# A change to a kernel

A Trainium2 kernel in Tile. Each change is traced through the code before it is run; then its result is given, and at the end why.

## The inputs

From the reference program:

~~~python
D_MODEL = 1024
BATCH = 1
SEQ = 1024
DEPTH = 1
CHUNK = 64
D_MIX = D_MODEL
GDN_HEADS = 4
GDN_HEAD_DIM = 128
GDN_WIDTH = GDN_HEADS * GDN_HEAD_DIM
SC_WIDTH = D_MIX - GDN_WIDTH
SC_GROUPS = 8
GDN_CONV = 4
SC_CONV = 3
D_FF = -(-8 * D_MODEL // (3 * 256)) * 256
RMS_EPS = 1e-6
L2_EPS = 1e-6
Q_OFF = 0
K_OFF = GDN_WIDTH
V_OFF = 2 * GDN_WIDTH
Z_OFF = 3 * GDN_WIDTH
A_OFF = 4 * GDN_WIDTH
BETA_OFF = A_OFF + GDN_HEADS
SCB_OFF = BETA_OFF + GDN_HEADS
SCC_OFF = SCB_OFF + SC_WIDTH
SCH_OFF = SCC_OFF + SC_WIDTH
D_IN = SCH_OFF + SC_WIDTH
kernel_name = "hybrid_gdn_shortconv_adaln_block"
_drawn_inputs = setup_inputs
def setup_inputs(seed: int = 0) -> dict:
    key = jax.random.key(seed)
    ks = jax.random.split(key, 20)
    f32 = jnp.float32
    nrm = lambda k, shape, scale: jax.random.normal(k, shape, f32) * scale
    dt = jnp.exp(jax.random.uniform(ks[8], (DEPTH, GDN_HEADS), f32, math.log(1e-3), math.log(1e-1)))
    return {
        "x": nrm(ks[0], (BATCH, SEQ, D_MODEL), 1.0),
        "c": nrm(ks[1], (BATCH, D_MODEL), 1.0),
        "w_ada": nrm(ks[2], (DEPTH, D_MODEL, 6 * D_MODEL), 0.5 * D_MODEL ** -0.5),
        "b_ada": nrm(ks[3], (DEPTH, 6 * D_MODEL), 0.02),
        "norm1_w": 1.0 + nrm(ks[4], (DEPTH, D_MODEL), 0.02),
        "w_in": nrm(ks[5], (DEPTH, D_MODEL, D_IN), D_MODEL ** -0.5),
        "conv_qkv_w": nrm(ks[6], (DEPTH, GDN_CONV, 3 * GDN_WIDTH), GDN_CONV ** -0.5),
        "A_log": jnp.log(jax.random.uniform(ks[7], (DEPTH, GDN_HEADS), f32, 1.0, 16.0)),
        "dt_bias": dt + jnp.log(-jnp.expm1(-dt)),
        "gdn_norm_w": 1.0 + nrm(ks[9], (DEPTH, GDN_HEAD_DIM), 0.02),
        "conv_short_w": nrm(ks[10], (DEPTH, SC_CONV, SC_WIDTH), SC_CONV ** -0.5),
        "w_out": nrm(ks[11], (DEPTH, D_MIX, D_MODEL), D_MIX ** -0.5),
        "norm2_w": 1.0 + nrm(ks[12], (DEPTH, D_MODEL), 0.02),
        "w_gate": nrm(ks[13], (DEPTH, D_MODEL, D_FF), D_MODEL ** -0.5),
        "w_up": nrm(ks[14], (DEPTH, D_MODEL, D_FF), D_MODEL ** -0.5),
        "w_down": nrm(ks[15], (DEPTH, D_FF, D_MODEL), D_FF ** -0.5),
        "norm_f_w": 1.0 + nrm(ks[16], (D_MODEL,), 0.02),
    }
def setup_inputs(seed=0):
    import zlib
    import numpy as np
    out = dict(_drawn_inputs(seed))
    spreads = {}
    factors = {'norm1_w': 5.691, 'gdn_norm_w': 64.0, 'norm2_w': 53.549, 'norm_f_w': 8.744}
    for name, (base, spread) in spreads.items():
        noise = np.random.default_rng([zlib.crc32(name.encode()), seed]).standard_normal(out[name].shape)
        drawn = base * np.exp(spread * noise) if base else spread * noise
        out[name] = __import__('jax').numpy.asarray(drawn.astype(out[name].dtype))
    for name, factor in factors.items():
        out[name] = (out[name] * factor).astype(out[name].dtype)
    return out
~~~

## The kernel

This version passes the check below. Parts that the changes do not touch are left out, as marked.

~~~python
import threading
from contextlib import ExitStack
import concourse.bass as bass
import concourse.tile as tile
from concourse import mybir
from concourse.masks import make_identity
from concourse._compat import with_exitstack
F32 = mybir.dt.float32
F32R = mybir.dt.float32r
BF16 = mybir.dt.bfloat16
AF = mybir.ActivationFunctionType
ALU = mybir.AluOpType
PSUM = bass.MemoryType.PSUM
DRAM = bass.MemoryType.DRAM
P = 128
# ... lines 16 to 20 left out
HT = 512
NF = 22
# ... lines 23 to 34 left out
HOLD = dict(pe=0.0, dve=0.12, act=0.12, sp=0.0, pool=0.0)
# ... lines 36 to 43 left out
A_IX = {n: i for i, n in enumerate(("A11", "A12", "S2", "S1", "S4", "S3", "A22"))}
# ... lines 45 to 66 left out
):
# ... lines 68 to 84 left out
    PE, DVE, ACT, POOL, SP = (Ordered(n, e) for n, e in (
        ("pe", nc.tensor), ("dve", nc.vector), ("act", nc.scalar), ("pool", nc.gpsimd), ("sp", nc.sync)))
# ... lines 87 to 92 left out
    def nm(s):
        n_id[0] += 1
        return f"{s}_{n_id[0]}"
# ... lines 96 to 98 left out
    cst = ctx.enter_context(tc.tile_pool(name="cst", bufs=1))
    hp_ = ctx.enter_context(tc.tile_pool(name="hp", bufs=1))
    wst = ctx.enter_context(tc.tile_pool(name="wst", bufs=1))
    psp = ctx.enter_context(tc.tile_pool(name="psp", bufs=1, space=PSUM))
    drp = ctx.enter_context(tc.tile_pool(name="drp", bufs=1, space=DRAM))
# ... lines 104 to 123 left out
    am_scr = drp.tile([NF // 2, 7, P, HT], F32, name="am_scr", tag="am_scr")
# ... lines 125 to 127 left out
    ones_r = cst.tile([P, P], F32R, name="ones", tag="ones")
    ones = ones_r.bitcast(F32)
# ... lines 130 to 132 left out
    warm = cst.tile([P, 1], F32, name="warm", tag="warm")
# ... lines 134 to 143 left out
        return wst.tile(list(shape), dtype, name=nm(tag), tag=f"{tag}{i % n}", bufs=1)
    def raw_t(shape=(P, HT), dtype=F32):
# ... lines 146 to 157 left out
    def dma(out, in_):
        SP.dma_start(out=out, in_=in_)
# ... lines 160 to 195 left out
        for _ in range(n):
# ... lines 197 to 212 left out
    def norm_rs(t, pool, tag, jt="junk", rs=None):
# ... lines 214 to 219 left out
        p1 = rsqrt_pow(rs, st[:, 1:2], 1)
# ... lines 221 to 223 left out
    for i, t in enumerate(x0):
        rs, sq, p0, p1 = norm_rs(t, sp, "n1")
# ... lines 226 to 236 left out
    accs = {m: psp.tile([P, HT], F32, name=nm("acc"), tag=f"b{i}") for i, m in enumerate(heads01)}
# ... lines 238 to 242 left out
        def tile(self, pool, shape, dtype, name, need=()):
            if self.sim.cur is not None:
                self.sim.request(["slot", self, need])
            t0, i = self.slots.pop(0)
            t = pool.tile(list(shape), dtype, name=nm(name), tag=f"{self.tag}{i}", bufs=1)
            self.sim.own(t, self, i, t0)
            return t
        def take(self, ids):
            self.slots = [s for s in self.slots if s[1] not in ids]
    class Sim:
# ... lines 253 to 334 left out
                busy = 0.15 + (0.1 if hasattr(k.get("scale"), "tensor") else 0.0) + big * 0.0007 + (0.19 if "accum_out" in k else 0.0)
# ... lines 336 to 355 left out
        def ready(self, eng, outs, ins):
            t = 0.0
            for w, aps in ((True, outs), (False, ins)):
                for ap in aps:
                    name, p0, p1, f0, f1, dram = self.region(ap)
# ... lines 361 to 366 left out
        def record(self, eng, outs, ins, end, read_end):
            for w, aps in ((False, ins), (True, outs)):
                for ap in aps:
                    name, p0, p1, f0, f1, dram = self.region(ap)
# ... lines 371 to 378 left out
        def either(self, ways):
            req = ["op", [[e, self.cost(e, op, a, k), None] for e, op, _, a, k in ways], 0]
            self.request(req)
            eng, _, call, a, k = ways[req[2]]
# ... lines 383 to 391 left out
        def data_time(self, aps):
            t = 0.0
            for ap in aps:
                name, p0, p1, f0, f1, _ = self.region(ap)
# ... lines 396 to 421 left out
        def run(self):
            while True:
# ... lines 424 to 444 left out
                _, t, _, way, task = min((c_ for c_ in cand if c_[3][0] == eng and c_[1] <= t0 + HOLD.get(eng, 0.0)), key=lambda c_: c_[:3])
# ... lines 446 to 479 left out
    for t, at in [(x0[0], 7.9), (x0[1], 9.4), (x0[2], 11.1), (x0[3], 12.3)] + [(cols_a, 5.0), (nb1, 9.7), (c_act, 4.0), (c_bc, 7.2)]:
        sim.acc[t.tensor.name] = [[0, P, 0, 1 << 30, at, True, None]]
# ... lines 482 to 487 left out
    GP = {t: sim.res(t, 4) for t in ("at", "L", "WQ", "egl", "kt", "Tt", "bk", "nq", "bv")}
# ... lines 489 to 492 left out
    def gt(tag, shape=(P, 4, P), dtype=F32):
        return GP[tag].tile(gp, list(shape), dtype, tag)
    def raw(shape=(P, HT), dtype=F32):
        return raws.tile(wst, list(shape), dtype, "raw")
    free = sim.free
    def ecopy(dst, src):
        sim.either([("act", "copy", nc.scalar.copy, (dst, src), {}), ("dve", "tensor_copy", nc.vector.tensor_copy, (dst, src), {})])
    def escale(dst, src, col):
        sim.either([("act", "activation", nc.scalar.activation, (dst, src, AF.Copy), dict(scale=col)),
                    ("dve", "tensor_scalar", nc.vector.tensor_scalar, (dst, src, col, None, ALU.mult), {})])
    def esplit(src, hi, lo):
        ecopy(hi, src)
        DVE.tensor_tensor(lo, src, hi.bitcast(F32), ALU.subtract)
# ... lines 506 to 523 left out
    def sums0():
        cb = c_bc.rearrange("p a b c -> p (a b c)")
        for k in range(KB):
# ... lines 527 to 529 left out
            for s_, col in ((1, s1c), (0, b1c)):
                r = mods[:, 2 * k + s_:2 * k + s_ + 1]
                DVE.scalar_tensor_tensor(t[:, s_], t[:, s_], 1.0, cb, ALU.mult, ALU.mult, accum_out=r)
                if s_:
                    ACT.activation(s1c[:, k:k + 1], r, AF.Identity, bias=nb1[:, k:k + 1], scale=n1c[:, k:k + 1])
# ... lines 535 to 550 left out
    def h_make(k, h, ps, first=None):
        hf = hfs.tile(sp, [P, HT], F32, "hf")
        ACT.activation(h[:, 0, :], ps, AF.Identity, bias=b1c[:, k:k + 1], scale=s1c[:, k:k + 1])
        if first is not None:
            first[k] = h
        if first and k:
            ACT.activation(hf, ps, AF.Identity, bias=b1c[:, k:k + 1], scale=s1c[:, k:k + 1])
        else:
            sim.either([("act", "activation", nc.scalar.activation, (hf, ps, AF.Identity), dict(bias=b1c[:, k:k + 1], scale=s1c[:, k:k + 1])),
                        ("dve", "tensor_scalar", nc.vector.tensor_scalar, (hf, ps, s1c[:, k:k + 1], b1c[:, k:k + 1], ALU.mult, ALU.add), {})])
        free(ps)
        DVE.tensor_tensor(h[:, 1, :], hf, h[:, 0, :].bitcast(F32), ALU.subtract)
        free(hf)
    def wsplit0():
        for k in range(KB):
# ... lines 566 to 570 left out
            DVE.tensor_tensor(u[:, 1, :], wr[k], u[:, 0, :].bitcast(F32), ALU.subtract)
            free(wr[k])
            whl[k] = u
    def acc0():
        for _ in range(HEAT[2]):
            mm(heat[:, 0:P], ones, ident)
        for k in range(KB):
# ... lines 578 to 581 left out
            for wi, xi, m in ways:
# ... lines 583 to 588 left out
                if k == KB - 1 and xi == 1:
                    done.add(("acc", m))
            free(whl[k])
    def evac_qkv(ps, m, hf):
# ... lines 593 to 607 left out
        if a == 2:
            vT[hd, hf] = vts.tile(b1p, [P, HT], F32, "vT")
            ACT.activation(vT[hd, hf], cv, AF.Silu)
        else:
            ACT.activation(qkT[hd, hf][:, 1 - a, :], cv, AF.Silu)
        free(cv)
        done.add(("qkv"[a], hd, hf))
    def setup():
# ... lines 616 to 625 left out
        DVE.tensor_tensor(wab[:, :, 8:16], wabr, wab[:, :, 0:8].bitcast(F32), ALU.subtract)
        free(wabr)
        done.add("wab")
    def first_evac(m):
        sim.wait(lambda: "cols_b" in done and "b1" in done and ("acc", m) in done)
        evac_qkv(accs[m], m, 0)
    def ab_phase(hf):
# ... lines 633 to 663 left out
        ACT.activation(eb, ab[:, :, 4:8], AF.Exp, scale=-1.0)
# ... lines 665 to 691 left out
        DVE.tensor_tensor(g_lo, flat(G), g_hi.bitcast(F32), ALU.subtract)
        dlt = sm("dlt")
        DVE.tensor_tensor(flat(dlt), pg[:, 16:32], flat(G), ALU.subtract)
# ... lines 695 to 700 left out
    def h1_load():
# ... lines 702 to 712 left out
        mm(ps, ones, flat(dg))
# ... lines 714 to 718 left out
    def h1_work():
        sim.wait(lambda: "x1" in done)
        while h1_left:
            k = h1_left.pop(0)
# ... lines 723 to 726 left out
            DVE.scalar_tensor_tensor(h[:, 1, :], hf, b1c[:, k:k + 1], h[:, 0, :].bitcast(F32), ALU.add, ALU.subtract)
# ... lines 728 to 772 left out
    def ev_z(h):
        def ev(ps, hf):
            zs = cvs.tile(b1p, [P, HT], F32, "zs")
            ACT.activation(zs, ps, AF.Silu)
# ... lines 777 to 797 left out
    def loader():
        sim.wait(lambda: "loads0" in done)
        while todo:
            sim.wait(lambda: any(may(kd_, hv_) for kd_, _, hv_ in todo))
            kind, i, halves = todo.pop(next(n for n, (kd_, _, hv_) in enumerate(todo) if may(kd_, hv_)))
# ... lines 803 to 814 left out
    def split_unit(it, n, r):
        u = hls.tile(wst, [P, 2, 4, P], F32R, "u")
        ecopy(u[:, 0], r)
        DVE.tensor_tensor(u[:, 1], r, u[:, 0].bitcast(F32), ALU.subtract)
# ... lines 819 to 822 left out
    def fill():
        while True:
# ... lines 825 to 827 left out
            it = items.pop(0)
            for hf in it["halves"]:
                ps = bank(dense, "acc")
                for k in range(KB):
# ... lines 832 to 835 left out
                    for n, (wi, xi) in enumerate(((0, 0), (0, 1), (1, 0))):
# ... lines 837 to 845 left out
        for m in M_ORD:
            ps = bank(dense, "o")
            us, sl = (us0, us1)[m // 4], slice(m % 4 * P, (m % 4 + 1) * P)
            for n, k in enumerate(KORD):
                sim.wait(lambda: k in us and k in Y[0])
                for j, (ui, yi) in enumerate(((0, 0), (0, 1), (1, 0))):
                    mm(ps, us[k][ui][:, sl], Y[0][k][yi], n == 0 and j == 0, n == KB - 1 and j == 2)
            sim.spawn(ev_o, PR["evac"], ps, m)
    M_ORD = (4, 5, 6, 7, 0, 1, 2, 3)
    sq_acc = []
    def ev_o(ps, m):
        sim.wait(lambda: ("x2", m) in done and "g1" in done)
# ... lines 858 to 860 left out
        if not sq_acc:
            sq_acc.append(wst.tile([P, HT], F32, name=nm("sq"), tag="aacc", bufs=1))
            ACT.activation(sq_acc[0], x_, AF.Square, scale=1.0 / 32.0)
            return
        r = raw()
        ACT.activation(r, x_, AF.Square, scale=1.0 / 32.0)
# ... lines 867 to 869 left out
    def ada():
# ... lines 871 to 873 left out
        for b in range(4):
# ... lines 875 to 884 left out
            if b == 0:
                done.add("g1")
            elif b == 1:
                DVE.tensor_tensor(db2, b2c[:, 4:8], b2c[:, 0:4], ALU.subtract)
                for a in (0, 1):
                    DVE.tensor_tensor(db3[:, a:a + 1], b2c[:, 6 + a:7 + a], b2c[:, 4 + a:5 + a], ALU.subtract)
            elif b == 2:
                DVE.scalar_tensor_tensor(s2c, s2c, 1.0, n2c, ALU.add, ALU.mult)
        gates[5] = wst.tile([P, D], F32, name=nm("gate"), tag="gate", bufs=1)
        for ch in range(2):
            dg = raw((P, 4, P))
            DVE.tensor_tensor(dg, bc1(ident, 4), bc2(g5c[:, 4 * ch:4 * ch + 4], P), ALU.mult)
            hl = [raw(dtype=F32R) for _ in range(2)]
# ... lines 898 to 907 left out
    xbd, S = [], {}
# ... lines 909 to 911 left out
    def decays(hf, h, rows, dec):
        st = sc_[hf]
        at, L, egl = gt("at"), gt("L"), gt("egl", (P, 4, 2))
        WQ = gt("WQ", (P, 4, 256))
# ... lines 916 to 919 left out
        DVE.tensor_tensor(L, pgv, bc1(mL, 4), ALU.add)
# ... lines 921 to 923 left out
        for t in range(4):
            ACT.activation(L[:, t, :], L[:, t, :], AF.Exp, bias=st["G"][:, t, h:h + 1], scale=-1.0)
# ... lines 926 to 928 left out
        dec[h] = dict(at=at, L=L, WQ=WQ, egl=egl)
    def stage_a(hf, h, dl, T, dec):
# ... lines 931 to 935 left out
        at, L, WQ, egl = (dec[h][n] for n in ("at", "L", "WQ", "egl"))
# ... lines 937 to 951 left out
        bk = gt("bk", (P, 4))
# ... lines 953 to 957 left out
        for t in range(4):
            DVE.scalar_tensor_tensor(L[:, t, :], pkk[:, tsl(t)], nav[:, t:t + 1], L[:, t, :], ALU.mult, ALU.mult)
        free(pkk)
        for r in range(4):
            dma(dl[r * 16 + h * 4:r * 16 + h * 4 + 4, :].rearrange("t (a b) -> a t b", a=32),
                L[32 * r:32 * r + 32, :, 32 * r:32 * r + 32])
        T[h] = dict(egl=egl, bk=bk, kt=kt, WQ=WQ, L=L, at=at, bv=bv)
        done.add(("L", hf, h))
        DVE.tensor_tensor(bk, av, hcol("eG"), ALU.mult)
# ... lines 967 to 969 left out
        DVE.tensor_tensor(L[:, 1:4:2, :], L[:, 1:4:2, :], bc1(offm, 2), ALU.mult)
        for c in range(2):
            ecopy(L[64 * c:64 * c + 32, 1:4:2, 64 * c + 32:64 * c + 64], L[64 * c + 32:64 * c + 64, 0:4:2, 64 * c:64 * c + 32])
# ... lines 973 to 992 left out
        T[h]["nq"] = nq
        done.add(("a", hf, h))
    us = {}
    def stage_v(hf, h, T):
        sim.wait(lambda: ("v", h, hf) in done and ("L", hf, h) in done and hf in us)
        v, bv = vT[h, hf], T[h]["bv"]
# ... lines 999 to 1008 left out
    def merge(hf, h, T, XA, DD):
        st, t_ = sc_[hf], T[h]
        u = us[hf]
        L = t_["L"]
        sim.wait(lambda: ("a", hf, h) in done)
        pP = bank(chb, "P")
        for g in range(2):
            mm(v3(pP[:, 32 * g:32 * g + P], 4), L[:, 2 * g + 1, :], bc1(DD[:, 1, 2 * h + g, :], 4))
# ... lines 1017 to 1029 left out
        DVE.tensor_tensor(t_["L"], t_["kt"], bc2(t_["bk"], P), ALU.mult)
        free(t_["bk"])
# ... lines 1032 to 1038 left out
        for t in range(4):
            mm(pw[:, tsl(t)], t_["L"][:, t, :], Tt[:, t, :])
        free(t_["L"])
# ... lines 1042 to 1047 left out
    def gdn(hf):
        sim.wait(lambda: hf in sc_ and "gp" in done and (hf == 0 or ("chain", 0) in done))
        st = sc_[hf]
        T, dec = {}, {}
# ... lines 1052 to 1058 left out
        for h in heads:
            sim.spawn(decays, PR["a"], hf, h, rows, dec)
            sim.spawn(stage_a, PR["a"], hf, h, dl, T, dec)
            sim.spawn(stage_v, PR["v"], hf, h, T)
# ... lines 1063 to 1066 left out
        sim.wait(lambda: all(("L", hf, h) in done for h in heads))
# ... lines 1068 to 1093 left out
        for h in heads:
            sim.spawn(merge, PR["m"], hf, h, T, XA, DD)
# ... lines 1096 to 1101 left out
        VV = gt("A", (P, 2, 4, P))
        V, V1 = VV[:, 0], VV[:, 1]
        POOL.memset(VV, 0.0)
        for t in range(4):
            qs = gt("qs")
            if t:
                POOL.memset(V[64:128], 0.0)
            for cc in range(2):
                r0 = 64 * cc
                rv, ro = slice(r0, r0 + 64), slice(64 - r0, 128 - r0)
                W = V1 if cc else V
                first, last = hf == t == cc == 0, hf == cc == 1 and t == 3
                if first:
                    ecopy(V[rv], u[rv, :, t, :])
                    POOL.memset(qs[ro], 0.0)
                else:
                    pA = bank(chb, "A")
                    for h in heads:
                        mm(pA[:, tsl(h)], T[h]["WQ"][:, t, cc * P:(cc + 1) * P], S[h])
                    DVE.tensor_tensor(W[rv], u[rv, :, t, :], v3(pA, 4)[rv], ALU.subtract)
                    if cc:
                        ecopy(V[rv], V1[rv])
                    ecopy(qs[ro], v3(pA, 4)[ro])
                    free(pA)
                if not last:
                    pK = bank(chb, "K")
                    for h in heads:
                        mm(pK[:, tsl(h)], T[h]["kt"][:, t, :], W[:, h, :])
                    for h in heads:
                        if first:
                            S[h] = gp.tile([P, P], F32, name=nm("S"), tag=f"S{h}", bufs=1)
                            ecopy(S[h], pK[:, tsl(h)])
                        else:
                            DVE.scalar_tensor_tensor(S[h], S[h], T[h]["egl"][:, t, cc:cc + 1], pK[:, tsl(h)], ALU.mult, ALU.add)
                    free(pK)
            pO = bank(chb, "O")
            for h in heads:
                mm(pO[:, tsl(h)], T[h]["at"][:, t, :], V[:, h, :])
# ... lines 1140 to 1143 left out
        for h in heads:
            for n in ("at", "WQ", "egl", "kt"):
                free(T[h][n])
        done.add(("chain", hf))
        for h in heads:
            sim.spawn(output, PR["out"], hf, h, T)
# ... lines 1150 to 1157 left out
    def output(hf, h, T):
        u = us[hf]
        o, nq = u[:, h], T[h]["nq"]
# ... lines 1161 to 1172 left out
        py = bank(chb, "y")
# ... lines 1174 to 1178 left out
        if hf:
            hi, lo = gt("at", (P, HT), F32R), gt("kt", (P, HT), F32R)
            esplit(zt, hi, lo)
            Y[1][h] = (hi, lo)
# ... lines 1183 to 1188 left out
    Y = [{}, {}]
# ... lines 1190 to 1192 left out
    def w_unit(k, ch, take, out_):
# ... lines 1194 to 1196 left out
        if k < 4:
            escale(hi, r, gnc)
            DVE.scalar_tensor_tensor(lo, r, gnc, hi.bitcast(F32), ALU.mult, ALU.subtract)
# ... lines 1200 to 1203 left out
    def load_y(k, hf, take):
# ... lines 1205 to 1210 left out
        Y[hf][k] = (hi, lo)
# ... lines 1212 to 1219 left out
    def take_lx(n):
        def take():
# ... lines 1222 to 1224 left out
            return gt("L", (P, HT), F32R), xbd[1][:, n, :]
# ... lines 1226 to 1229 left out
    def series(jobs):
        while jobs:
            job = jobs.pop(0)
            job[0](*job[1:])
    def y0():
        sim.wait(lambda: "h0" in done and all(("y", 0, h) in done for h in heads) and all(("sc", i, 0) in done for i in range(4)))
        jobs = [(load_y, k, 0, wait_slot("h0", k, 0)) for k in KORD]
        for _ in range(2):
            sim.spawn(series, PR["y0"], jobs)
    def w_out_units():
        sim.wait(lambda: "loaded" in done and len(Y[0]) > 5)
        jobs = [(w_unit, k, 1, take_lx(n) if n < 4 else take_hl, us1) for n, k in enumerate(KORD)]
        jobs += [(w_unit, k, 0, wait_slot(("hfree", n), n, 1), us0) for n, k in enumerate(KORD)]
        for _ in range(4):
            sim.spawn(series, PR["wu"], jobs)
    def y1():
        sim.wait(lambda: ("chain", 1) in done)
        jobs = [(load_y, k, 1, take_wq) for k in KORD[:4]]
        for _ in range(2):
            sim.spawn(series, PR["y0"], jobs)
    pools = {}
    def coordinator():
# ... lines 1252 to 1266 left out
        for i in range(4):
            gp.tile([P, 4, P], F32, name=nm("L_0"), tag=f"L{i}", bufs=1)
# ... lines 1269 to 1278 left out
        for i, m in enumerate(M_ORD):
# ... lines 1280 to 1286 left out
    for f, key in ((load0, "load0"), (sums0, "sums0"), (xh0, "h0"), (wsplit0, "w0"), (acc0, "acc")):
# ... lines 1288 to 1294 left out
    for _ in range(2):
# ... lines 1296 to 1305 left out
    def gt(tag, shape=(P, 4, P), bufs=2):
        return gp.tile(list(shape), F32, name=nm(tag), tag=tag + "0", bufs=1)
# ... lines 1308 to 1310 left out
    def bank_tile(b, name):
        return psp.tile([P, HT], F32, name=nm(name), tag=f"b{b % 8}")
    HN = HT // 2
    tq = {n: hp_.tile([P, 2, 2, HN], F32R, name=n, tag=n) for n in ("q1", "q2", "q3")}
    def x2h(m, hf):
        return x2[m][:, hf * HT:(hf + 1) * HT]
    def w_out_t(m, b, hook=None):
        ps = bank_tile(b, "o")
        us, sl = (us0, us1)[m // 4], slice(m % 4 * P, (m % 4 + 1) * P)
        for n, k in enumerate(KORD):
            if n == 6 and hook:
                hook()
            for j, (ui, yi) in enumerate(((0, 0), (0, 1), (1, 0))):
                pmm(ps, us[k][ui][:, sl], Y[1][k][yi], n == 0 and j == 0, n == KB - 1 and j == 2)
# ... lines 1325 to 1327 left out
    def add_sq():
        if sq_new[0] is not None:
            DVE.tensor_tensor(sq[1], sq[1], sq_new[0], ALU.add)
            sq_new[0] = None
    def evict(m, ps):
        add_sq()
        DVE.scalar_tensor_tensor(x2h(m, 1), ps, g1c[:, m:m + 1], x2h(m, 1), ALU.mult, ALU.add)
        if 1 not in sq:
            sq[1] = wst.tile([P, HT], F32, name=nm("sq"), tag="aacc", bufs=1)
            ACT.activation(sq[1], x2h(m, 1), AF.Square, scale=1.0 / 32.0)
        else:
            sq_new[0] = raw_t()
            ACT.activation(sq_new[0], x2h(m, 1), AF.Square, scale=1.0 / 32.0)
        spill.append((x2t_scr[m], x2h(m, 1)))
    spill, low_q = [], []
    def lows(n=0):
        while len(low_q) > n:
            low_q.pop(0)()
    st_, tm = {}, {}
    def row_sums(hf, b):
        ps = st_[hf] = bank_tile(b, "ss")
        for t in range(4):
            pmm(ps[:, t:t + 1], sq[hf][:, t * P:(t + 1) * P], ones[:, 0:1], True, True)
    def row_root(hf):
        ps = st_[hf]
        st = cst.tile([P, 8], F32, name=nm("st"), tag="n2", bufs=2)
        rs = st[:, 4:8]
        if hf:
            ACT.activation(st[:, 0:4], ps[:, 0:4], AF.Sqrt, bias=eps_c)
            DVE.reciprocal(rs, st[:, 0:4])
        else:
            DVE.tensor_scalar(st[:, 0:4], ps[:, 0:4], EPS, None, ALU.add)
            rsqrt_pow(rs, st[:, 0:4], 4)
        dg = st_[hf] = raw_t([P, 4, P])
        DVE.tensor_tensor(dg, bc1(ident, 4), bc2(rs, P), ALU.mult)
    RSb = {}
    def row_bc(hf, b):
        RSb[hf] = bank_tile(b, "RS")
        pmm(RSb[hf], ones, flat(st_[hf]), True, True)
    def scale(m, hf):
        DVE.scalar_tensor_tensor(x2h(m, hf), x2h(m, hf), s2c[:, m:m + 1], RSb[hf], ALU.mult, ALU.mult)
    def halves(src, hi, lo, col=None):
        if col is None:
            ACT.copy(hi, src)
            low_q.append(lambda: DVE.tensor_tensor(lo, src, hi.bitcast(F32), ALU.subtract))
        else:
            ACT.activation(hi, src, AF.Identity, bias=col, scale=1.0)
            low_q.append(lambda: DVE.scalar_tensor_tensor(lo, src, col, hi.bitcast(F32), ALU.add, ALU.subtract))
# ... lines 1376 to 1381 left out
    def turn0(m):
        t = raw_t()
        DVE.transpose(t, x2h(m, 0))
        for dst, src in rows_of(t, m, 0):
            dma(dst, src)
    def h_first(m):
        h = H[m][0] = h_slot(m, 0)
        halves(x2h(m, 0), h[:, 0, :], h[:, 1, :], b2c[:, m:m + 1])
    fq = {}
    def inner_half(a):
# ... lines 1392 to 1394 left out
        pa, pb = x2h(4 + a, 0), x2h(6 + a, 0)
        f1, f2, f3 = fq[a] = t[0][:, a, 0:HN], t[0][:, a, HN:HT], t[1][:, a]
        DVE.tensor_tensor(f1, pa[:, HN:HT], pa[:, 0:HN], ALU.subtract)
        DVE.tensor_tensor(f2, pb[:, HN:HT], f1, ALU.subtract)
        DVE.tensor_tensor(f3, pb[:, HN:HT], pa[:, HN:HT], ALU.subtract)
# ... lines 1400 to 1403 left out
    def inner_last(a):
        t = wst.tile([P, 2, HN], F32, name=nm("qt"), tag="aacc", bufs=1)
        DVE.tensor_tensor(t, H[6 + a][0][:, :, 0:HN].bitcast(F32), tq["q2"][:, :, a, :].bitcast(F32), ALU.subtract)
# ... lines 1407 to 1410 left out
    def early_load():
        e_raw[0, 0] = cst.tile([P, 4, P], F32, name=nm("er"), tag="ct")
        for i, nq in enumerate(((0, 1), (1, 0), (1, 1))):
# ... lines 1414 to 1416 left out
    def early_cast(n):
        e_u[n] = [hl_t([P, 2, 4, P]) for _ in range(2)]
        for q in range(2):
            halves(e_raw[n, q], e_u[n][q][:, 0], e_u[n][q][:, 1])
    OB = (3, 4, 5, 0, 1, 2, 4, 5)
# ... lines 1422 to 1424 left out
    ps = w_out_t(M_ORD[0], OB[0])
    row_sums(0, 7)
    row_root(0)
    turn0(7)
    evict(M_ORD[0], ps)
    turn0(0)
    ps = w_out_t(M_ORD[1], OB[1], lambda: row_bc(0, 6))
    nxt = [1, 2, 3]
    for n, m in enumerate((4, 5, 6, 7, 0, 1, 2, 3)):
        scale(m, 0)
        h_first(m)
        lows(1)
        if nxt:
            turn0(nxt.pop(0))
        if n in (0, 4, 7):
            i = {0: 1, 4: 2, 7: 3}[n]
            evict(M_ORD[i], ps)
            ps = w_out_t(M_ORD[i + 1], OB[i + 1])
    lows()
# ... lines 1444 to 1448 left out
    lows(4)
    evict(M_ORD[4], ps)
    ps = w_out_t(M_ORD[5], OB[5])
    inner_split(2)
    early_cast(1)
    lows(2)
    ps_o = {i: w_out_t(M_ORD[i], OB[i]) for i in (6, 7)}
    evict(M_ORD[5], ps)
    lows()
    g_ctx.__exit__(None, None, None)
    m_ctx = tc.tile_pool(name="mp", bufs=1, side="left", reuse_waits="tile")
    mp = m_ctx.__enter__()
    xq = None
    NP = NF // 2
    class Weights:
        def __init__(self, p):
            self.p, self.m, self.both = p, {}, {}
        def load(self, half):
            p = self.p
            if p == 0:
                t = [mp.tile([P, 4, 2, P], F32, name=nm("R"), tag="gl", bufs=4) for _ in range(2)]
# ... lines 1470 to 1472 left out
            for q, src in enumerate((wgate, wup)):
# ... lines 1474 to 1480 left out
        def new(self, n):
            S = mp.tile([P, 2, 4, P], F32, name=nm("S"), tag="S", bufs=2)
            self.m[n] = [S[:, 0], S[:, 1]]
            self.both[n] = S
        def sum(self, n, q_, a, b, op):
            if n in self.m:
                pass
            elif n == "S3":
                self.m[n], self.both[n] = self.m["A21"], self.both.get("A21")
            elif n == "S4":
                self.m[n], self.both[n] = self.m["A12"], self.both.get("A12")
            else:
                self.new(n)
# ... lines 1494 to 1498 left out
        def sum_n(self, n, q_=(0, 1)):
            self.sum(n, q_, *{"S1": ("A21", "A22", ALU.add), "S2": ("S1", "A11", ALU.subtract),
                          "S3": ("A11", "A21", ALU.subtract), "S4": ("A12", "S2", ALU.subtract)}[n])
        def cast(self, n, q):
            u = slot()
            ACT.copy(u[:, 0], self.m[n][q])
            self.u = getattr(self, "u", {})
            self.u.setdefault(n, [None, None])[q] = u
        def low(self, n, q):
            u = self.u[n][q]
            DVE.tensor_tensor(u[:, 1], self.m[n][q], u[:, 0].bitcast(F32), ALU.subtract)
        def mat(self, n):
            for q in range(2):
                self.cast(n, q)
                self.low(n, q)
        def inner_sums(self):
            g, u = self.m["A12"]
            L = self.L = mp.tile([P, 4, 2, P], F32, name=nm("L"), tag="L", bufs=1)
            DVE.tensor_tensor(L[:, 0], u[:, 0:2], u[:, 2:4], ALU.add)
            DVE.tensor_tensor(L[:, 1], L[:, 0], g[:, 0:2], ALU.subtract)
            DVE.tensor_tensor(L[:, 3], g[:, 0:2], u[:, 0:2], ALU.subtract)
            DVE.tensor_tensor(L[:, 2], g[:, 2:4], L[:, 1], ALU.subtract)
            Lf = L.rearrange("p s k c -> p (s k) c")
            self.iu = [None] * 4
            self.src = [g, Lf[:, 0:4], Lf[:, 4:8], u[:, 2:4]]
        def inner_cast(self, i):
            u = self.iu[i] = slot()
            ACT.copy(u[:, 0] if i < 3 else u[:, 0, 2:4], self.src[i])
        def inner_low(self, i):
            u = self.iu[i]
            hi, lo = (u[:, 0], u[:, 1]) if i < 3 else (u[:, 0, 2:4], u[:, 1, 2:4])
            DVE.tensor_tensor(lo, self.src[i], hi.bitcast(F32), ALU.subtract)
    n_slot = [0]
    def slot():
        n_slot[0] += 1
        n = n_slot[0] - 12
        if n <= 0 or n % 8 in (5, 6, 7, 0):
            return hl_t([P, 2, 4, P])
        return mp.tile([P, 2, 4, P], F32R, name=nm("u"), tag="gl", bufs=4)
    B = {"B11": [H[k][0] for k in range(4)], "B21": [H[k][0] for k in range(4, 8)]}
    for n in ("T1", "T2", "T3", "T4", "B22"):
        B[n] = [None] * 4
    def t_make(n, k, src, col=None):
        t = B[n][k] = h_slot(k + (4 if n == "B22" else 0), 1) if n in ("T1", "B22") else \
            mp.tile([P, 2, HT], F32R, name=nm(n), tag=f"{n}_{k}", bufs=1)
        halves(src, t[:, 0, :], t[:, 1, :], col)
    def part(n, q):
        W[0].cast(n, q)
        W[0].low(n, q)
    W = {0: Weights(0)}
    bk = {p: [{n: 6 * p + 2 * j + q for j, n in enumerate("XYZ")} for q in (0, 1)] for p in range(NP)}
    c = {p: {} for p in range(NP)}
    def run(p, s, q_=(0, 1)):
        b, an, bn, first = STEPS[s]
        if first and 0 in q_:
            for q in (0, 1):
                bk[p][q][b] = bank_tile(bk[p][q][b], "acc")
        for q in q_:
            u, ps = W[p].u[an][q], bk[p][q][b]
            for k in range(4):
                x_ = B[bn][k]
                for n, (wi, xi) in enumerate(((0, 0), (0, 1), (1, 0))):
# ... lines 1561 to 1569 left out
    def inner(p, ms):
        if p not in iw:
            x_, yz = bank_tile(bk[p][0]["Y"], "acc"), bank_tile(bk[p][1]["Y"], "acc")
            iw[p] = dict(yz=yz, y=yz[:, 0:HN], z=yz[:, HN:HT], x=x_[:, 0:HN])
        for m in ms:
            i, k0, d = INNER[m]
            first = m in ("m1", "m2", "m5")
            u = W[p].iu[i]
            for k in range(2):
                for n, (wi, xi) in enumerate(((0, 0), (0, 1), (1, 0))):
                    pmm(iw[p][d], u[:, wi, k0 + k, :], inner_b(m, k, xi), first and k == 0 and n == 0, k == 1 and n == 2, not first)
            if m in ("m1", "m5", "m6", "m7"):
                if p not in ik:
                    ik[p] = mp.tile([P, 4, HN], F32, name=nm("L"), tag="L", bufs=1)
                ACT.copy(ik[p][:, {"m1": 0, "m6": 1, "m5": 2, "m7": 3}[m]], iw[p][d])
# ... lines 1585 to 1592 left out
    def cc(p, n):
        if p == 0 and n == "p1":
            c[p][n] = [cst.tile([P, HT], F32, name=nm("cc"), tag="ct"),
                       wst.tile([P, HT], F32, name=nm("cc"), tag="aacc", bufs=1)]
        elif p == 0 and n == "u2":
            t = mp.tile([P, 2, HT], F32, name=nm("cc"), tag="L", bufs=1)
            c[p][n] = [t[:, 0], t[:, 1]]
        else:
            t = xq.tile([P, 2, HT], F32, name=nm("cc"), tag="cc", bufs=4)
            c[p][n] = [t[:, 0], t[:, 1]]
    def keep(p, n, b):
        cc(p, n)
        for q in (0, 1):
            ACT.copy(c[p][n][q], bk[p][q][b])
    def close(p, n, b):
        for q in (0, 1):
            DVE.tensor_tensor(c[p][n][q], c[p][n][q], bk[p][q][b], ALU.add)
    def silu(p, n):
        ACT.activation(c[p][n][0], c[p][n][0], AF.Silu)
    def act(p, n):
        DVE.tensor_tensor(c[p][n][0], c[p][n][1], c[p][n][0], ALU.mult)
    pend = []
    def flush():
        while pend:
            dma(*pend.pop(0))
    def store(p, n, t):
        pend.append((am_scr[p, A_IX[n]], t))
# ... lines 1620 to 1625 left out
        t = cst.tile([P, HT], F32, name=nm("to"), tag="ct")
# ... lines 1627 to 1639 left out
    def prep_sums(j, get=raw_tile):
        b11, b12, b21, b22 = bd[0, 0], bd[0, 1], bd[1, 0], bd[1, 1]
        t1 = get()
        t2 = wst.tile([P, HT], F32, name=nm("bt"), tag="aacc", bufs=1)
        t4 = cst.tile([P, HT], F32, name=nm("bt"), tag="ct")
        DVE.tensor_tensor(t1, b12, b11, ALU.subtract)
        DVE.tensor_tensor(b12, b22, b12, ALU.subtract)
        DVE.tensor_tensor(t2, b22, t1, ALU.subtract)
        DVE.tensor_tensor(t4, b21, t2, ALU.subtract)
        for n, t in (("T1", t1), ("T3", b12), ("T2", t2), ("T4", t4), ("B11", b11), ("B21", b21), ("B22", b22)):
            pend.append((bm_scr[j, B_IX[n]], t))
    def block(p, s):
        w, n = W.get(p), W.get(p + 1)
        last = p == NP - 1
        if s == 0:
            if p > 0:
                o = p - 1
                a12 = c[o]["z5"][1]
                ACT.activation(a12, bk[o][0]["X"], AF.Silu)
                DVE.tensor_tensor(a12, bk[o][1]["X"], a12, ALU.mult)
                store(o, "A12", a12)
            if w:
                w.sum_n("S1")
                w.sum_n("S2")
                for q in (0, 1):
                    w.cast("S2", q)
            if w:
                for q in (0, 1):
                    w.low("S2", q)
        elif s == 1:
            if w:
                if p < 2:
                    keep(p, "p1", "X")
                w.cast("S1", 0)
                w.cast("S1", 1)
            if p > 0:
                o = p - 1
                a11, s1, a21 = c[o]["p1"][0], c[o]["p1"][1], c[o]["u2"][0]
                DVE.tensor_tensor(a11, s1, a11, ALU.subtract)
                DVE.tensor_tensor(a21, c[o]["z5"][1], a11, ALU.subtract)
                store(o, "S2", a11)
                store(o, "S4", a21)
            if w:
                w.low("S1", 0)
                w.low("S1", 1)
                w.sum_n("S3")
        elif s == 2:
            if p < 2:
                close(p, "p1", "Y")
            else:
                close_inner(p, "p1")
            w.cast("S3", 0)
            silu(p, "p1")
            w.cast("S3", 1)
            w.low("S3", 0)
            w.low("S3", 1)
            act(p, "p1")
            store(p, "A11", c[p]["p1"][0])
            w.sum_n("S4")
        elif s == 3:
            keep(p, "u2", "X")
            w.mat("S4")
            prep_gate(p - 1)
        elif s == 4:
            keep(p, "z5", "Z")
            w.mat("A22")
            prep_sums(p - 1)
            if last:
                first_mats(0, "A11", am_scr)
        elif s == 5:
            if p:
                close(p, "z5", "X")
            if n:
                n.cast("A11", 0)
            silu(p, "z5")
            if n:
                n.cast("A11", 1)
                n.low("A11", 0)
                n.low("A11", 1)
            act(p, "z5")
            store(p, "A22", c[p]["z5"][0])
            if last:
                first_mats(1, "B11", None)
        elif s == 6:
            close(p, "u2", "Z")
# ... lines 1725 to 1727 left out
            elif n:
                n.cast("A12", 0)
            silu(p, "u2")
            if n and p:
                n.inner_cast(1)
                n.inner_low(0)
                n.inner_low(1)
            elif n:
                n.cast("A12", 1)
                n_slot[0] += 2
                n.low("A12", 0)
                n.low("A12", 1)
            act(p, "u2")
            a11, a21, a22, s1, s3 = c[p]["p1"][0], c[p]["u2"][0], c[p]["z5"][0], c[p]["p1"][1], c[p]["u2"][1]
            DVE.tensor_tensor(s1, a21, a22, ALU.add)
            DVE.tensor_tensor(s3, a11, a21, ALU.subtract)
            store(p, "S1", s1)
            store(p, "S3", s3)
            if n and p:
                for i in (2, 3):
                    n.inner_cast(i)
                    n.inner_low(i)
            if last:
                first_mats(2, "A12", am_scr)
    def down_src(n, j):
        return am_scr[j, A_IX[n]] if n in A_IX else bm_scr[j, B_IX[n]]
    dm = {}
    GROUPS = [("H", 0, 0), ("H", 0, 1), ("H", 4, 0), ("H", 4, 1), ("hl",), ("wu",), ("wu",)]
    n_grp = [0]
    def group(n):
        g = GROUPS[n_grp[0] % 7]
        n_grp[0] += 1
        us = []
        for j in range(n):
            if g[0] == "H":
                h = h_slot(g[1] + j, g[2])
                us.append((h[:, 0, :], h[:, 1, :]))
            else:
                t = hl_t([P, 2, HT]) if g[0] == "hl" else dp.tile([P, 2, HT], F32R, name=nm("wu"), tag="wu", bufs=8)
                us.append((t[:, 0, :], t[:, 1, :]))
        return us
    first_raw = {}
    def first_load(i, n):
        first_raw[i] = xq.tile([P, 4, HT], F32, name=nm("R"), tag="R", bufs=2)
        for j in range(4):
            dma(first_raw[i][:, j], down_src(n, j))
    def first_mats(i, n, _):
        dm[0, n] = group(4)
        for j, u in enumerate(dm[0, n]):
            split(first_raw[i][:, j], u[0], u[1], DVE)
# ... lines 1778 to 1783 stand in the diff
        for q, k in order:
            x_ = B[bn][k]
            for n, (wi, xi) in enumerate(((0, 0), (0, 1), (1, 0))):
                pmm(banks[q], W[0].u[an][q][:, wi, k, :], x_[:, xi, :], first and k == 0 and n == 0, k == 3 and n == 2, not first)
# ... lines 1788 to 1870 stand in the diff
    xq_ctx = tc.tile_pool(name="xq", bufs=1, side="right", reuse_waits="tile")
    xq = xq_ctx.__enter__()
    xq.tile([P, 2, 4, 2, P], F32, name="R0", tag="R", bufs=2)
# ... lines 1874 to 1907 stand in the diff
                prep_load(p - 1)
                if 2 <= p < 10:
                    turn_load(p - 2)
            if s == 1 and 2 <= p < 10:
                turn1(p - 2)
            if s == 3 and p < NP - 1:
                W[p + 1] = Weights(p + 1)
                W[p + 1].load(0)
            if s == 5 and p < NP - 1:
                W[p + 1].load(1)
            if p == NP - 1 and s in (3, 5, 6):
                first_load(*{3: (0, "A11"), 5: (1, "B11"), 6: (2, "A12")}[s])
            if s != 6:
                flush()
            if s == 1 and p > 1:
                keep(p, "p1", "X")
                inner(p, ("m1", "m2", "m5", "m6", "m3"))
            elif s == 2 and p > 1:
                run(p, s, (0,))
                inner(p, ("m7",))
                run(p, s, (1,))
                inner(p, ("m4",))
# ... lines 1930 to 1935 stand in the diff
    dp = ctx.enter_context(tc.tile_pool(name="dp", bufs=1, side="left", reuse_waits="tile"))
    NRW = 16
    n_raw = [0]
    def ring():
        n_raw[0] += 1
        if (n_raw[0] - 1) % (NRW + 4) < 4:
            return raw_tile()
        return dp.tile([P, HT], F32, name=nm("rw"), tag="rw", bufs=NRW)
    seq_d = [(ci, s) for ci in range(len(CHUNKS)) for s in range(7)]
    names = [(ci, STEPSD[s][1:3]) for ci, s in seq_d]
    raws = {}
    def load_one(n, q, j):
        if n < len(seq_d):
            ci, ab = names[n]
            f0, nf = CHUNKS[ci]
            if j < nf:
                raws[n, q, j] = ring()
                dma(raws[n, q, j], down_src(ab[q], f0 + j))
    def split_one(n, q, j):
        if n < len(seq_d):
            ci, ab = names[n]
            nf = CHUNKS[ci][1]
            if j < nf:
                if j == 0:
                    dm[ci, ab[q]] = group(nf)
                u = dm[ci, ab[q]][j]
                split(raws.pop((n, q, j)), u[0], u[1], DVE)
    AHEAD = 10
    def ahead(n, both):
        return ((n + both, 0), (n + both, 1)) if n < AHEAD else ((n + both, 1), (n + both + 1, 0)) if n > AHEAD else             ((n + both, 0), (n + both, 1), (n + both + 1, 0))
    def load_pair(n, j):
        for m, q in ahead(n + 1, 2):
            load_one(m, q, j)
    def split_pair(n, j):
        for m, q in ahead(n, 2):
            split_one(m, q, j)
    first_load(3, "B21")
    for j in range(4):
        load_pair(-1, j)
    block(NP, 0)
    first_mats(3, "B21", None)
    block(NP, 1)
    ACT.activation(warm, ones[:, 0:1], AF.Sqrt)
    flush()
    xq_ctx.__exit__(None, None, None)
    dq = ctx.enter_context(tc.tile_pool(name="dq", bufs=1, side="right", reuse_waits="tile"))
    xo = [dq.tile([P, D], F32, name=f"xo_{t}", tag=f"xo_{t}") for t in range(NT)]
# ... lines 1983 to 1986 left out
    ADDS = {"A11": (0, 0), "A12": (0, 0), "S2": (0, 1), "S1": (1, 1), "S4": (0, 1), "S3": (1, 1), "A22": (1, 0)}
    def prod_d(ci, s, i):
# ... lines 1989 to 1991 left out
        if first:
            bd_[b, i] = bank_tile(sets[(ci + (b != "X")) % 2][i], "dn")
        ps = bd_[b, i]
        sl = slice(i * P, (i + 1) * P)
        for j in range(nf):
            a, u = dm[ci, an][j], dm[ci, bn][j]
            for m, (ai, ui) in enumerate(((0, 0), (0, 1), (1, 0))):
                pmm(ps, a[ai][:, sl], u[ui], first and j == 0 and m == 0, j == nf - 1 and m == 2, not first)
        return ps
    def add_out(ci, s, i, ps):
# ... lines 2002 to 2005 left out
        if ci == LASTC and an == "A22" and t == NT - 1:
            DVE.reciprocal(fst[t - 1][:, 3:4], fst[t - 1][:, 2:3])
        DVE.tensor_tensor(xo[t][:, cs], xo[t][:, cs], ps, ALU.add)
        if ci == LASTC and an == "A22" and t == NT - 1:
            final(t - 1, (1,))
        if ci < LASTC or an not in ("A12", "S4", "S3", "A22"):
# ... lines 2012 to 2014 left out
        ACT.activation(junk, xo[t][:, cs], AF.Square, scale=1.0 / 32.0, accum_out=st[:, ch:ch + 1])
        if an in ("A12", "S3"):
# ... lines 2017 to 2019 left out
        elif t >= NT - 2:
            if t == NT - 1:
                final(t - 1, (0,))
            ACT.activation(st[:, 2:3], st[:, 0:1], AF.Sqrt, bias=st[:, 1:2], scale=1.0)
# ... lines 2024 to 2028 left out
    def final(t, chs=(1, 0)):
        for ch in chs:
            cs = slice(ch * HT, (ch + 1) * HT)
            dst = outs[t * P:(t + 1) * P, cs]
            if t >= NT - 2 and ch == 1:
                ACT.activation(xo[t][:, cs], xo[t][:, cs], AF.Copy, scale=fst[t][:, 3:4])
# ... lines 2035 to 2042 left out
    def settle(k):
        while adds and adds[0][0] <= k:
            _, (ci, s, i), ps = adds.pop(0)
            add_out(ci, s, i, ps)
            if ci == LASTC and STEPSD[s][1] in ("S4", "A22"):
# ... lines 2048 to 2050 left out
    for k, (n, i) in enumerate(slots):
# ... lines 2052 to 2070 left out
        while finals and finals[0][0] <= k:
            final(finals.pop(0)[1])
    settle(len(slots))
    for _, t in finals:
        final(t)
def _laid_out(a):
    import numpy as np
    col = lambda v: v.reshape(-1, P).T
    w, wi = a["w_ada"][0], a["w_in"][0]
    d = {n: a[n] for n in ("x", "A_log", "dt_bias", "w_out", "w_gate", "w_up", "w_down", "norm_f_w")}
    d["x_t"] = a["x"][0].T.reshape(KB, P, D)
    d["c_cols"] = col(a["c"])
    d["cols"] = np.concatenate([col(a[n]) for n in ("norm1_w", "b_ada", "norm2_w", "gdn_norm_w", "conv_qkv_w", "conv_short_w")], axis=1)
    d["w_mod"] = w.T.reshape(6, KB, P, D).transpose(1, 2, 0, 3)
# ... lines 2085 to 2106 left out
def kernel(**inputs):
# ... lines 2108 to 2113 left out
    for name in _ARGS:
        a = _np.ascontiguousarray(laid[name])
        arrays[f"in_{name}_dram"] = a
        args.append(nc.dram_tensor(f"in_{name}_dram", a.shape, mybir.dt.from_np(a.dtype), kind="ExternalInput").ap())
# ... lines 2118 to 2122 left out
~~~

## The check

Each version is built for the chip and then run in the instruction-level simulator with its race detector on. The run must end, and the outputs must be finite and agree with the reference within bounds. A version can fail by a data race, a semaphore race, a deadlock, NaN or inf, wrong values, a read of memory that it has not written, or a refusal by the build. The simulator fills memory that was never written with NaN and refuses most reads of bytes that still belong to an earlier tile. Tile gives a tile its slot at its first write; tiles of one tag take their slots in the order in which the code first writes them, while other ready work may be reordered; a deadlock over slots is found when the kernel is built.

## Change 1, to the kernel above

~~~diff
--- before.py
+++ after.py
@@ -1778,6 +1778,9 @@
     W[0].u = {"A11": e_u[0], "A12": e_u[1]}
     for half in (0, 1):
         W[0].load(half)
+    for tag, shape, bufs in [("S", [P, 2, 4, P], 2)] * 2 + [(f"T2_{k}", [P, 2, HT], 1) for k in range(4)] + [("L", [P, 2, HT], 1)] + \
+            [(f"{n}_{k}", [P, 2, HT], 1) for n in ("T3", "T4") for k in range(4)]:
+        mp.tile(shape, F32R if tag[0] == "T" else F32, name=nm("room"), tag=tag, bufs=bufs)
     def run0(an, bn, banks, first, order=None, hooks={}):
         order = order or [(q, k) for q in (0, 1) for k in range(4)]
         n_mm = 0
@@ -1788,83 +1791,89 @@
                 n_mm += 1
                 if n_mm in hooks:
                     hooks[n_mm]()
-    def cast0(n, q):
-        if n in ("S2", "S4"):
-            u = mp.tile([P, 2, 4, P], F32R, name=nm("u"), tag="T4_" + str(q + (2 if n == "S4" else 0)), bufs=1)
-            n_slot[0] += 1
-            ACT.copy(u[:, 0], W[0].m[n][q])
-            W[0].u.setdefault(n, [None, None])[q] = u
-        else:
-            W[0].cast(n, q)
+    def w_low(n, q):
         low_q.append(lambda: W[0].low(n, q))
-    for n in ("S1", "S2", "S4", "S3"):
-        W[0].sum_n(n)
-        if n in ("S2", "S4"):
-            cast0(n, 0)
-            cast0(n, 1)
+    def cast_in(n, q, tag, bufs=1):
+        u = mp.tile([P, 2, 4, P], F32R, name=nm("u"), tag=tag, bufs=bufs)
+        n_slot[0] += 1
+        ACT.copy(u[:, 0], W[0].m[n][q])
+        W[0].u.setdefault(n, [None, None])[q] = u
+        w_low(n, q)
+    W[0].new("S2")
+    W[0].new("S1")
+    W[0].sum_n("S1")
+    W[0].sum_n("S2")
+    cast_in("S2", 0, "T4_0")
+    cast_in("S2", 1, "T4_1")
+    evict(M_ORD[6], ps_o[6])
+    W[0].sum_n("S4")
+    cast_in("S1", 1, "T3_3")
+    cast_in("S4", 0, "T4_2")
+    cast_in("S4", 1, "T4_3")
+    ACT.activation(warm, ones[:, 0:1], AF.Sqrt)
+    lows(3)
+    add_sq()
+    lows(2)
+    evict(M_ORD[7], ps_o[7])
     lows()
-    evict(M_ORD[6], ps_o[6])
+    add_sq()
     for d in spill:
         dma(*d)
     spill.clear()
-    ACT.activation(warm, ones[:, 0:1], AF.Sqrt)
-    add_sq()
-    evict(M_ORD[7], ps_o[7])
-    add_sq()
-    dma(*spill.pop())
-    b0 = {n: [bank_tile(2 * j + q, "acc") for q in (0, 1)] for j, n in enumerate("XY")}
-    run0("A11", "B11", b0["X"], True, hooks={12: lambda: row_sums(1, 7), 20: lambda: (row_root(1), row_bc(1, 6))})
+    b0 = {n: [bank_tile(2 * j + q, "acc") for q in (0, 1)] for j, n in enumerate("XYZ")}
+    b0["V"] = [bank_tile(6 + q, "acc") for q in (0, 1)]
+    bk[0] = [{n: b0[n][q] for n in "XYZ"} for q in (0, 1)]
+    turns = [(q, k) for k in range(4) for q in (0, 1)]
+    W[0].sum_n("S3")
+    cast_in("S3", 0, "S", 2)
+    W[0].cast("S1", 0)
+    run0("A11", "B11", b0["X"], True, hooks={12: lambda: row_sums(1, 7)})
+    row_root(1)
+    W[0].low("S1", 0)
+    row_bc(1, 6)
+    cast_in("S3", 1, "S", 2)
     run0("A12", "B21", b0["Y"], True)
-    for q in (0, 1):
-        cast0("S1", q)
     lows()
     scale(4, 1)
     for k in range(4):
         t_make("B22", k, x2h(4 + k, 1), b2c[:, 4 + k:5 + k])
-        if k < 3:
-            scale(5 + k, 1)
-        lows(1)
-    turns = [(q, k) for k in range(4) for q in (0, 1)]
-    b0["Z"] = [bank_tile(4 + q, "acc") for q in (0, 1)]
-    bk[0] = [{n: b0[n][q] for n in "XYZ"} for q in (0, 1)]
-    for k in range(4):
+        scale(5 + k if k < 3 else 0, 1)
+        lows()
+    run0("S4", "B22", b0["Z"], True, turns)
+    for k in range(1, 4):
         scale(k, 1)
-        lows()
-        if k == 0:
-            run0("S4", "B22", b0["Z"], True, turns)
+    keep(0, "p1", "X")
+    for q in (0, 1):
+        W[0].cast("A22", q)
+        w_low("A22", q)
+    def t1(k):
         g0, g1 = x2h(k, 0), x2h(k, 1)
         DVE.tensor_tensor(g0, g1, g0, ALU.subtract)
+        t_make("T1", k, g0)
+    def t2(k):
         tm[k] = raw_t()
-        DVE.tensor_tensor(tm[k], x2h(4 + k, 1), g0, ALU.subtract)
+        DVE.tensor_tensor(tm[k], x2h(4 + k, 1), x2h(k, 0), ALU.subtract)
         t_make("T2", k, tm[k], b2c[:, 4 + k:5 + k])
-        if k == 0:
-            keep(0, "p1", "X")
-    ACT.activation(warm, ones[:, 0:1], AF.Silu)
-    for k in range(4):
-        t_make("T1", k, x2h(k, 0))
-        lows(1)
-        if k == 0:
-            run0("S2", "T2", b0["X"], False, turns)
-    b0["V"] = [bank_tile(6 + q, "acc") for q in (0, 1)]
-    keep(0, "u2", "X")
-    for k in range(4):
+    def t3(k):
         g1 = x2h(k, 1)
         DVE.scalar_tensor_tensor(g1, x2h(4 + k, 1), db2[:, k:k + 1], g1, ALU.add, ALU.subtract)
-        if k == 0:
-            lows()
+        t_make("T3", k, g1)
+    def t4(k):
+        DVE.tensor_tensor(tm[k], x2h(4 + k, 0), tm[k], ALU.subtract)
+        t_make("T4", k, tm[k])
+    for n, make in enumerate((t1, t2, t3)):
+        for k in range(4):
+            make(k)
+            lows(1)
+        if n == 0:
+            ACT.activation(warm, ones[:, 0:1], AF.Silu)
             run0("S1", "T1", b0["V"], True, turns)
-        t_make("T3", k, g1)
-        if k in (0, 1):
-            cast0("S3", k)
-        lows(1)
+        elif n == 1:
+            run0("S2", "T2", b0["X"], False, turns)
+    keep(0, "u2", "X")
+    run0("S3", "T3", b0["X"], False, turns)
     for k in range(4):
-        DVE.tensor_tensor(tm[k], x2h(4 + k, 0), tm[k], ALU.subtract)
-        if k == 0:
-            lows()
-            run0("S3", "T3", b0["X"], False)
-        t_make("T4", k, tm[k])
-        if k in (0, 1):
-            cast0("A22", k)
+        t4(k)
         lows(1)
     lows()
     x2_ctx.__exit__(None, None, None)
@@ -1874,34 +1883,37 @@
     W[1] = Weights(1)
     W[1].load(0)
     W[1].load(1)
-    keep(0, "z5", "X")
-    run0("A22", "T4", b0["X"], False, [(0, 0), (0, 1), (1, 0), (1, 1), (0, 2), (1, 2), (0, 3), (1, 3)])
+    cc(0, "z5")
+    for q in (0, 1):
+        ACT.copy(c[0]["z5"][q], b0["X"][q])
+    run0("A22", "T4", b0["X"], False, turns)
     for q in (0, 1):
         W[1].cast("A11", q)
         W[1].low("A11", q)
         c2, c5 = c[0]["u2"][q], c[0]["z5"][q]
+        DVE.tensor_tensor(c2, c2, b0["V"][q], ALU.add)
         DVE.tensor_tensor(c5, c5, b0["V"][q], ALU.add)
-        DVE.tensor_tensor(c2, c2, b0["V"][q], ALU.add)
-    close(0, "p1", "Y")
-    silu(0, "p1")
     silu(0, "z5")
     W[1].cast("A12", 0)
     W[1].cast("A12", 1)
     n_slot[0] += 2
-    act(0, "p1")
-    dma(am_scr[0, A_IX["A11"]], c[0]["p1"][0])
     W[1].low("A12", 0)
     W[1].low("A12", 1)
-    close(0, "u2", "Z")
-    silu(0, "u2")
     act(0, "z5")
     store(0, "A22", c[0]["z5"][0])
-    act(0, "u2")
-    a11, a21, a22, s1, s3 = c[0]["p1"][0], c[0]["u2"][0], c[0]["z5"][0], c[0]["p1"][1], c[0]["u2"][1]
-    DVE.tensor_tensor(s1, a21, a22, ALU.add)
-    DVE.tensor_tensor(s3, a11, a21, ALU.subtract)
-    store(0, "S1", s1)
-    store(0, "S3", s3)
+    def rest0():
+        close(0, "p1", "Y")
+        silu(0, "p1")
+        close(0, "u2", "Z")
+        silu(0, "u2")
+        act(0, "p1")
+        dma(am_scr[0, A_IX["A11"]], c[0]["p1"][0])
+        act(0, "u2")
+        a11, a21, a22, s1, s3 = c[0]["p1"][0], c[0]["u2"][0], c[0]["z5"][0], c[0]["p1"][1], c[0]["u2"][1]
+        DVE.tensor_tensor(s1, a21, a22, ALU.add)
+        DVE.tensor_tensor(s3, a11, a21, ALU.subtract)
+        store(0, "S1", s1)
+        store(0, "S3", s3)
     for p in range(1, NP):
         for s in range(7):
             if s == 0:
@@ -1930,6 +1942,8 @@
             else:
                 run(p, s)
             block(p, s)
+            if p == 1 and s == 0:
+                rest0()
             if p == 1 and s in LATE:
                 LATE[s]()
     m_ctx.__exit__(None, None, None)
~~~

### Trace

Step 1. The diff, hunk by hunk.
- Hunk 1 adds `mp.tile(... name=nm("room") ...)` calls for tags S, T2_k, L, T3_k and T4_k. None of these tiles is written.
- Hunk 2a replaces `cast0` with `w_low` and `cast_in`. S2 goes to T4_0/T4_1, S1 q1 to T3_3, S4 to T4_2/T4_3, and S3 to tag S. S1 q0 and A22 still go through `slot()`.
- Hunk 2b moves `evict` of `ps_o[6]` and `ps_o[7]` (banks 4 and 5), the spill DMAs and the warm Sqrt.
- Hunk 2c creates X (banks 0,1), Y (2,3), Z (4,5) and V (6,7) up front. `row_sums(1, 7)` stays a hook; `row_root` and `row_bc(1, 6)` leave the hooks.
- Hunk 2d rebuilds the scale loop and the T1..T4 construction as `t1`..`t4`, with new places for `lows` and `run0`.
- Hunk 3 spells out `keep(0, "z5", "X")`, changes the order of the A22 product, swaps the two V adds and moves the rest into `rest0`.
- Hunk 4 calls `rest0()` after `block(1, 0)`.

Step 2. Room tiles. A tile takes its slot at its first write, so these hold nothing. Sizes: [P,2,4,P] and [P,2,HT] are both 1024 four-byte elements, 4096 B per partition, equal to the later L shapes [P,4,HN] and [P,4,2,P]. All these tags were already used before `x2_ctx` exits, so the set does not grow.

Step 3. Does tag S deadlock? `new("S2")`, `new("S1")`, then two S3 tiles, with bufs=2. The S2 sums end with `sum_n("S4")` and its lows run under `lows(3)`, so S2's slot is free before `cast_in("S3", 0, "S", 2)`. The second S3 tile waits for S1, whose last readers `cast("S1", 0)` and `low("S1", 0)` are written earlier in the code. No cycle appears.

Step 4. Borrowed tags. T4_0/T4_1 hold S2 until `run0("S2", "T2")`, and `t4(0)`, `t4(1)` come afterwards. T4_2/T4_3 hold S4, whose product is earlier still. T3_3 holds S1 q1, read by `run0("S1", "T1")` before `t3(3)`. The `n_slot` count is 2+1+2+1+1+1+2 = 10; the old code gave 2+2+2+2+2 = 10, so W[1]'s casts meet the same branches of `slot()`.

Step 5. In-place sums. S4 overwrites A12 and S3 overwrites A21. `sum_n("S1")`, which reads A21, comes first, and the A12 halves come from `e_u[1]`, whose lows were drained by the `lows()` after `evict(M_ORD[5], ps)`. Sound.

Step 6. Banks. V's tiles are created before `row_sums(1, 7)` and `row_bc(1, 6)`, but V is first written in `run0("S1", "T1", b0["V"], ...)`, after the last `scale(k, 1)` has read `RSb[1]` in bank 6 and `row_root` has read bank 7. Z in banks 4,5 is first written after both evictions. The banks are free in code order.

Step 7. The lows before the first products. Queue after the casts: S2q0, S2q1, S1q1, S4q0, S4q1. `lows(3)` runs the two S2 lows, `lows(2)` runs S1q1, and `lows()` the rest. S3 q0 and q1 are drained by the `lows()` after `run0("A12", ...)`. The B22 loop ends each trip with `lows()`, so `run0("S4", "B22", ...)` finds every low half written.

Step 8. The new T loop:
`for k in range(4): make(k); lows(1)`, followed inside the n loop by `run0("S1", "T1", b0["V"], True, turns)` at n == 0.
`t_make` calls `halves`, which issues the high half at once (`ACT.copy(hi, src)`) and only appends the low half: `low_q.append(lambda: DVE.tensor_tensor(lo, ...))`. `lows(n)` pops `while len(low_q) > n`.
Trip by trip at n = 0: the queue starts with A22 q0 and A22 q1.
- k=0 adds T1_0, length 3; `lows(1)` runs both A22 lows and leaves T1_0.
- k=1 adds T1_1; T1_0 runs and T1_1 stays.
- k=2 leaves T1_2.
- k=3 leaves T1_3.
Then comes the warm Silu, and `run0` is traced with T1_3's low half still a lambda in the queue.

Step 9. Does anything drain the queue before the matmul reads it? `run0` sets `order`, runs `x_ = B[bn][k]` and issues `pmm(banks[q], ..., x_[:, xi, :], ...)` for (wi, xi) in (0,0), (0,1), (1,0). It then counts `n_mm` and calls hooks, and this call passes none. The body holds no `lows`. The body of `pmm` is left out, but it is a matmul wrapper with no printed link to `low_q`. `turns` ends with (0, 3) and (1, 3), so at k=3, xi=1 the operand is `B["T1"][3][:, 1, :]`, which no instruction issued so far has written.

Step 10. Could Tile order the later write first? Dependencies are tracked as instructions are traced. `t2(0)` followed by `lows(1)` traces the T1_3 low after the matmul, so it becomes a write after a read and waits for that read. The code it replaces placed these drains explicitly: `if k == 0: lows()` stood just before `run0("S1", "T1", ...)`, and the old S2 product came after `t_make("T1", 0, ...)` and `lows(1)` had pushed out T2_3.

Step 11. What do those bytes hold? T1_3 is `h_slot(3, 1)`, a fresh tile in an H slot. The slots passed through `wait_slot(("hfree", n), n, 1)` carried the w_out units before, so the printed lines point to an earlier tile's bytes in its second half. The body of `h_slot` is left out. Either way the half is unwritten for this tile, and the simulator refuses such a read of earlier bytes.

Step 12. The pattern repeats. At n = 1, T2_3's low is pending when `run0("S2", "T2", ...)` is traced. At n = 2, T3_3's low is pending at `run0("S3", "T3", ...)`, where T3_3 last held S1 q1. Only T4 is followed by a full `lows()` before its product.

Step 13. The tail. `tm[k]` is rewritten by `t4` only after the T2 lows have run. `rest0` reads p0's Y (2,3) and Z (4,5) before s=1. For p=1, X takes banks 6,7 after the V adds, and Y takes 0,1 after `block(1, 0)` has read X. `block(1, 0)` overwrites `z5[1]`, while `rest0` uses `z5[0]`. S1 and S3 are flushed at s=1, ahead of `block(1, 1)`. No further fault shows here.

Step 14. Ranking. The reads in steps 8 to 12 occur on every schedule, because trace order fixes them. The first is the S1·T1 product at k=3, xi=1, reading a low half that nothing has written yet. The forecast is a refused read of memory not written for that tile.

Verdict before the run: it reads memory that it has not written, or goes out of bounds (chance of passing: 4 in 100).

### Result

The version read memory that it had not written, or went out of bounds.

~~~text
RuntimeError: Attempt to read data for sbuf tensor h3_1_1003_5546 (id: 795) accessed memory that's potentially conflicting with
  - h3_1_837_4498 (line 169, id: 673)
~~~

## Trying a fix

Step 8 found it: the refused tensor `h3_1_1003_5546` (id 795) carries the name of T1_3 from `h_slot(3, 1)`, and `h3_1_837_4498` (id 673, line 169) is the earlier tile. A full drain before each product cures this and step 12's repeats.

~~~diff
--- before.py
+++ after.py
@@ -1866,4 +1866,5 @@
             make(k)
             lows(1)
+        lows()
         if n == 0:
             ACT.activation(warm, ones[:, 0:1], AF.Silu)
~~~

After each of the three T loops the queue is empty, so the S1, S2 and S3 products follow every low half of T1, T2 and T3 in trace order, and T4 already has its drain. No tile is added. The drained sources are not overwritten before that point. What remains is a fault hidden behind the first one: the left-out ring behind `slot()`, the borrowed tags, or `rest0`. The printed order gives no sign of one. Chance of passing: 86 in 100.

The patched version passed the check.

The pass confirms that the first read is cured; the patched version was not run on a chip. The drains for T2_3 and T3_3 were not tested alone. The name `h_slot(3, 1)` for the refused tensor is a likely reading, as that body is left out. With the added `lows()`, each product waits for the write of its last low half, which is no longer left to the next pass's first trip. A drain just before each of the three `run0` calls would also serve.

## Why change 1 failed

The deciding rule comes from the check: the simulator refuses most reads of bytes that still belong to an earlier tile, and the read of this matmul's operand is one of them. The write of a low half must therefore be traced before its product, since Tile sees only a write after a read when the order is reversed.

The old kernel was protected by `if k == 0: lows()` before the T1 and T3 products, and by `t_make("T1", 0, ...)` with `lows(1)` before the T2 product.

A chip would be harmed too (not run): by code order the matmul would use stale low-half bytes, giving wrong values.

The trace in hindsight. Step 8 decided it and holds: the queue was followed trip by trip to T1_3, and step 9 carried it to the operand at k=3, xi=1. The result fits step 11, which expected an earlier tile's bytes in the H slot. The recount agrees: ten `n_slot` increments, five queued lows before `lows(3)`, and two A22 lows run at k=0.

Step 9 rested on the unseen body of `pmm`, step 11 on that of `h_slot`, and step 13 on the unseen `STEPS`. Step 12's further reads, of T2_3 and T3_3, follow from the same count; the patched version drains the queue before both, but the failing run stopped at its first refused read and showed neither.

To carry over. When a loop with deferred writes is regrouped, count what a partial drain such as `lows(1)` leaves queued after the last trip, and check that it has been issued before the first consumer of that last tile.
